# A change to a kernel

A Trainium2 kernel in Tile. Each change is traced through the code before it is run; then its result is given, and at the end why.

## The inputs

From the reference program:

~~~python
D_MODEL = 2048
BATCH = 1
SEQ = 256
DEPTH = 1
HEAD_DIM = 128
N_ATTN_HEADS = 8
ATTN_WIDTH = N_ATTN_HEADS * HEAD_DIM
N_CONV_GROUPS = 8
CONV_CH = N_CONV_GROUPS * HEAD_DIM
MIX_WIDTH = ATTN_WIDTH + CONV_CH
IN_COLS = 3 * ATTN_WIDTH + 2 * CONV_CH
CONV_K = 31
MOBA_BLOCK = 256
MOBA_TOPK = 3
Q_CHUNK = 128
D_FF = -(-8 * D_MODEL // (3 * 256)) * 256
N_MOD = 6
RMS_EPS = 1e-6
LN_EPS = 1e-5
NEG_INF = -1e30
kernel_name = 'hybrid_conv_moba_block'
_drawn_inputs = setup_inputs
def setup_inputs(seed: int = 0) -> dict:
    key = jax.random.key(seed)
    ks = jax.random.split(key, 18)
    def nrm(k, shape, s):
        return jax.random.normal(k, shape, jnp.float32) * s
    L, D = DEPTH, D_MODEL
    return {
        'x': nrm(ks[0], (BATCH, SEQ, D), 1.0),
        'c': nrm(ks[1], (BATCH, D), 1.0),
        'ada_w': nrm(ks[2], (L, D, N_MOD * D), 0.5 * D ** -0.5),
        'ada_b': nrm(ks[3], (L, N_MOD * D), 0.02),
        'mix_pre_g': 1.0 + nrm(ks[4], (L, D), 0.02),
        'mix_post_g': 1.0 + nrm(ks[5], (L, D), 0.02),
        'w_in': nrm(ks[6], (L, D, IN_COLS), D ** -0.5),
        'conv_w': nrm(ks[7], (L, CONV_K, CONV_CH), CONV_K ** -0.5),
        'conv_b': nrm(ks[8], (L, CONV_CH), 0.02),
        'conv_ln_g': 1.0 + nrm(ks[9], (L, CONV_CH), 0.02),
        'conv_ln_b': nrm(ks[10], (L, CONV_CH), 0.02),
        'w_out': nrm(ks[11], (L, MIX_WIDTH, D), MIX_WIDTH ** -0.5),
        'ffn_pre_g': 1.0 + nrm(ks[12], (L, D), 0.02),
        'ffn_post_g': 1.0 + nrm(ks[13], (L, D), 0.02),
        'w_gate': nrm(ks[14], (L, D, D_FF), D ** -0.5),
        'w_up': nrm(ks[15], (L, D, D_FF), D ** -0.5),
        'w_down': nrm(ks[16], (L, D_FF, D), D_FF ** -0.5),
    }
def setup_inputs(seed=0):
    import zlib
    import numpy as np
    out = dict(_drawn_inputs(seed))
    spreads = {}
    factors = {'mix_pre_g': 8.0,
     'mix_post_g': 8.0,
     'conv_b': 21.736,
     'conv_ln_g': 35.452,
     'conv_ln_b': 36.734,
     'ffn_pre_g': 22.328,
     'ffn_post_g': 32.511}
    for name, (base, spread) in spreads.items():
        noise = np.random.default_rng([zlib.crc32(name.encode()), seed]).standard_normal(out[name].shape)
        drawn = base * np.exp(spread * noise) if base else spread * noise
        out[name] = __import__('jax').numpy.asarray(drawn.astype(out[name].dtype))
    for name, factor in factors.items():
        out[name] = (out[name] * factor).astype(out[name].dtype)
    return out
~~~

## The kernel

This version passes the check below. Parts that the changes do not touch are left out, as marked.

~~~python
import heapq
from collections import deque
from contextlib import ExitStack
import concourse.bass as bass
import concourse.tile as tile
from concourse import mybir
from concourse._compat import with_exitstack
from concourse.masks import make_causal_mask, make_identity
F32 = mybir.dt.float32
F32R = mybir.dt.float32r
AF = mybir.ActivationFunctionType
ALU = mybir.AluOpType
AX = mybir.AxisListType
P = 128
D = 2048
NT = 2
KB = 16
NH = 8
AW = 1024
CCH = 1024
CT = 8
TAPS = 31
DFF = 5632
HALO = TAPS - 1
RMS_EPS = 1e-6
LN_EPS = 1e-5
SCALE = 128.0 ** -0.5
NEG = -1e30
SH1, SC1, G1, SH2, SC2, G2 = range(6)
CFG = {
    "raw": 4, "wh": 5, "wl": 4, "t2": 4, "heads": 2, "acc": 2,
    "nw": 2,
    "nact": 0,
    "mode": {SC1: "pppp", SH1: "pppp", G1: "pppp", SC2: "pppp", SH2: "pppp", G2: "dddd"},
    "qkv": ((0, 0, 4), (0, 4, 8), (0, 8, 12), (0, 12, 16)),
    "parts": ((0, 1, 2, 3), (4, 5, 6, 7), (8, 9, 10)),
    "g1_from": 0, "c_from": 0, "g2_from": 8,
}
class Slots:
    def __init__(self, tiles):
        self.free = deque(tiles)
class Buf:
    def __init__(self, pool):
        self.pool, self.t, self.left = pool, None, 0
class Task:
    __slots__ = ("eng", "cost", "prio", "emit", "bufs", "lag", "wait", "succ", "seq", "done")
class Plan:
    HOP = 0.12
    def __init__(self):
        self.tasks = []
        self.wq, self.aq = deque(), deque()
    def add(self, eng, cost, prio, emit, deps=(), bufs=(), lag=0.0):
        t = Task()
        t.eng, t.cost, t.prio, t.emit, t.bufs, t.lag = eng, cost, prio, emit, list(bufs), lag
        t.wait, t.succ, t.seq, t.done = 0, [], len(self.tasks), False
        for d in set(x for x in deps if x is not None):
            d.succ.append(t)
            t.wait += 1
        for b in t.bufs:
            b.left += 1
        self.tasks.append(t)
        return t
    @staticmethod
    def can(t):
        need = {}
        for b in t.bufs:
            if b.t is None:
                need[b.pool] = need.get(b.pool, 0) + 1
        return all(len(p.free) >= n for p, n in need.items())
    def order(self, nw):
        out, events, ready = [], [], {}
        busy = {}
        n = [0]
        state = {"w_out": 0}
        def push(at, kind, t):
            n[0] += 1
            heapq.heappush(events, (at, n[0], kind, t))
        def arm(t, at):
            push(at, "ready", t)
        def start(t, now):
            for b in t.bufs:
                if b.t is None:
                    b.t = b.pool.free.popleft()
            out.append(t)
            busy[t.eng] = True
            push(now + t.cost, "free", t)
            push(now + t.cost + t.lag, "done", t)
        def pick_dma(now):
            w = self.wq[0] if self.wq else None
            a = self.aq[0] if self.aq else None
            a_ok = a is not None and a["t"].wait == 0 and self.can(a["t"])
            w_ok = w is not None and self.can(w["t"])
            ahead = sum(1 for x in state.setdefault("open", []) if not x.done)
# ... lines 94 to 109 left out
        for t in self.tasks:
            ready.setdefault(t.eng, [])
            if t.wait == 0 and t.eng != "DMA":
                arm(t, 0.0)
        now = 0.0
        left = len(self.tasks)
        while True:
            for eng, q in ready.items():
# ... lines 118 to 131 left out
                for h in held:
                    heapq.heappush(q, h)
            if not events:
                break
            now = events[0][0]
            while events and events[0][0] <= now + 1e-9:
                _, _, kind, t = heapq.heappop(events)
                if kind == "ready":
                    heapq.heappush(ready[t.eng], (t.prio, t.seq, t))
                elif kind == "free":
                    busy[t.eng] = False
                else:
                    t.done = True
                    left -= 1
                    for b in t.bufs:
                        b.left -= 1
                        if b.left == 0:
                            b.pool.free.append(b.t)
                    for s in t.succ:
                        s.wait -= 1
                        if s.wait == 0 and s.eng != "DMA":
                            arm(s, now + (0.02 if s.eng == t.eng else self.HOP))
        self.span = now
        if left:
            for e, q in ready.items():
                print(e, [(round(p_, 3), t.emit.__qualname__, [b.t is not None for b in t.bufs]) for p_, _, t in sorted(q)[:4]])
        assert left == 0, "the plan stops with %d tasks left" % left
        return out
class Job:
    def __init__(self, pool, stat, kdeps, evac):
        self.stat, self.kdeps, self.evac = stat, kdeps, evac
        self.ps = [Buf(pool) for _ in range(NT)]
        self.n = 0
@with_exitstack
def block_kernel(ctx, tc, x, c, ada_w, ada_b, mix_pre_g, mix_post_g, w_in, conv_w, conv_b,
                 ln_g, ln_b, w_out, ffn_pre_g, ffn_post_g, w_gate, w_up, w_down, out):
    nc = tc.nc
    ada_w, w_in, w_out, w_gate, w_up, w_down = (w[0] for w in (ada_w, w_in, w_out, w_gate, w_up, w_down))
    x, out, conv_w = x[0], out[0], conv_w[0]
    sb = ctx.enter_context(tc.tile_pool(name="sb", bufs=1))
    pp = ctx.enter_context(tc.tile_pool(name="pp", bufs=1, space=bass.MemoryType.PSUM))
    ctx.enter_context(tc.manual_schedule())
    def sbt(shape, name, dt=F32):
        return sb.tile(shape, dt, name=name)
    raw_pool = Slots([sbt([P, 4, 512], "raw%d" % i) for i in range(CFG["raw"])])
    wh_pool = Slots([sbt([P, 2, 512], "wh%d" % i, F32R) for i in range(CFG["wh"])])
    wl_pool = Slots([sbt([P, 2, 512], "wl%d" % i, F32R) for i in range(CFG["wl"])])
    t2_pool = Slots([sbt([P, 512], "t2_%d" % i) for i in range(CFG["t2"])])
    hd_pool = Slots([sbt([P, 512], "hd%d" % i) for i in range(CFG["heads"])])
    ac_pool = Slots([sbt([P, 512], "ac%d" % i) for i in range(CFG["acc"])])
    br_pool = Slots([sbt([1, 512], "brow")])
    pa_pool = Slots([pp.tile([P, 512], F32, name="pa%d" % i) for i in range(4)])
    pt_pool = Slots([pp.tile([P, 512], F32, name="pt%d" % i) for i in range(4)])
    shapes = {
        "hT": ("A", [P, 2, KB, 256], F32R), "y1": ("A", [P, NT, D], F32), "h2": ("A", [P, 2, KB, 256], F32R),
        "ag": ("AG", [P, NT, 2 * CCH], F32), "prod": ("AG", [P, 2, CT, 256], F32),
        "mixc": ("AG", [P, 2, CT, 256], F32R), "hid0": ("AG", [P, KB, 256], F32R),
        "xt": ("X", [P, NT, D], F32), "mixa": ("X", [P, 2, NH, 256], F32R), "hid1": ("X", [P, KB, 256], F32R),
        "qkv": ("Q", [P, NT, 3 * AW], F32), "y2": ("Q", [P, NT, D], F32),
        "conv": ("CV", [P, CT * (256 + HALO) + CT * 256], F32), "x1": ("CV", [P, NT, D], F32),
    }
    made = {}
    def T(name):
        if name not in made:
            tag, shape, dt = shapes[name]
            made[name] = sb.tile(shape, dt, tag="slot" + tag, name=name)
        return made[name]
# ... lines 199 to 203 left out
    def f32(ap):
        return ap.bitcast(F32)
    def wsrc(w, row, col):
        return w[row:row + 512, col:col + 512].rearrange("(k p) n -> p k n", p=P)
    setf = gain
    rows = setf[:, 0:128]
    r = 0
    col_of = {}
    for name, src, n in (("c", c, 16), ("mpg", mix_pre_g, 16), ("fpg", ffn_pre_g, 16),
                         ("cb", conv_b, 8), ("lg", ln_g, 8), ("lb", ln_b, 8)):
        (nc.sync if name == "c" else nc.gpsimd).dma_start(rows[r:r + n, :], src.rearrange("o (a b) -> (o a) b", b=P))
        col_of[name] = (r, r + n)
        r += n
# ... lines 217 to 219 left out
    ident = sbt([P, P], "ident")
# ... lines 221 to 237 left out
    stats = sbt([P, 64], "stats")
    s1, b1, s2, b2 = (sbt([P, KB], n) for n in ("s1", "b1", "s2", "b2"))
# ... lines 240 to 251 left out
    def gcol(name, i, n=1):
        a = col_of[name][0] + i
        return cols[:, a:a + n]
    plan = Plan()
    add = plan.add
    def act(o, i, f=AF.Copy, **kw):
        return lambda: nc.scalar.activation(get(o), get(i), f, **kw)
    def get(a):
        return a() if callable(a) else a
    def rsqrt_task(dst, src, deps, prio, parts=None):
        if parts is not None:
            deps = [add("DVE", 0.1, prio, lambda: nc.vector.reduce_sum(dst, parts, axis=AX.X), deps)]
            src = dst
        def f():
            nc.gpsimd.tensor_scalar(dst, src, 1.0 / D, RMS_EPS, op0=ALU.mult, op1=ALU.add)
            nc.gpsimd.tensor_tensor(dst, dst, mhalf[:, 0:1], op=ALU.pow)
        return add("POOL", 0.5, prio, f, deps)
    r1, rs1 = [], []
    for t in range(NT):
        def ld(t=t):
            nc.scalar.dma_start(T("xt")[:, t, :], x[P * t:P * t + P, :])
# ... lines 273 to 276 left out
        r1.append(q)
    def ada(m, q, before, after=0, prio=0.5, deps0=()):
        mode = CFG["mode"][m][q]
        acc = Buf(ac_pool)
        ps = Buf(pt_pool) if mode == "p" else None
        prev = None
        for kq in range(4):
            raw = Buf(raw_pool)
            load = add("DMA", 2.92, 0, lambda kq=kq, raw=raw: nc.sync.dma_start(raw.t, wsrc(ada_w, 512 * kq, m * D + 512 * q)), bufs=[raw], lag=2.0)
            plan.aq.append({"t": load, "before": before, "after": after})
            if mode == "p":
                def f(kq=kq, raw=raw):
                    for k in range(4):
                        nc.tensor.matmul(ps.t[32 * k:32 * k + 32, :], cpad[:, 4 * kq + k, :], raw.t[:, k, :],
                                         start=kq == 0, stop=kq == 3, tile_position=(0, 32 * k), skip_group_check=True)
                prev = add("PE", 1.03, prio, f, [load, prev], [raw, ps])
            else:
                def f(kq=kq, raw=raw):
                    for k in range(4):
                        s = cact[:, 4 * kq + k:4 * kq + k + 1]
                        if kq == 0 and k == 0:
                            nc.vector.tensor_scalar(acc.t, raw.t[:, k, :], s, None, op0=ALU.mult)
                        else:
                            nc.vector.scalar_tensor_tensor(acc.t, raw.t[:, k, :], s, acc.t, op0=ALU.mult, op1=ALU.add)
                prev = add("DVE", 2.4, prio, f, [load, prev], [raw, acc])
        if mode == "p":
            prev = add("ACT", 0.55, prio, lambda: nc.scalar.activation(acc.t, ps.t, AF.Copy), [prev], [ps, acc])
        pt = Buf(pt_pool)
        if m in (G1, G2):
            br = Buf(br_pool)
            a = add("POOL", 1.1, prio, lambda: nc.gpsimd.dma_start(br.t, ada_b[:, m * D + 512 * q:m * D + 512 * q + 512]), [prev], [br], lag=2.5)
            a = add("DVE", 0.6, prio, lambda: nc.vector.tensor_add(acc.t[0:1, :], acc.t[0:1, :], br.t), [a], [br, acc])
            a = add("PE", 0.86, prio, lambda: nc.tensor.matmul(pt.t, ones, acc.t, start=True, stop=True), [a], [pt, acc])
            g = gain[:, 512 * q:512 * q + 512]
            return add("DVE", 0.63, prio, lambda: nc.vector.tensor_mul(g, g, pt.t), [a] + list(deps0), [pt])
        def sums():
            for j in range(4):
                nc.tensor.matmul(pt.t[:, j:j + 1], acc.t[:, P * j:P * j + P], ones[:, 0:1], start=True, stop=True)
        a = add("PE", 0.42, prio, sums, [prev], [pt, acc])
        def fin():
            bias = adab[:, 16 * m + 4 * q:16 * m + 4 * q + 4]
            if m in (SH1, SH2):
                dst = b1 if m == SH1 else b2
                nc.vector.tensor_add(dst[:, 4 * q:4 * q + 4], pt.t[:, 0:4], bias)
            else:
                dst, g = (s1, "mpg") if m == SC1 else (s2, "fpg")
                d = dst[:, 4 * q:4 * q + 4]
                nc.vector.tensor_add(d, pt.t[:, 0:4], bias)
                nc.vector.scalar_tensor_tensor(d, d, 1.0, gcol(g, 4 * q, 4), op0=ALU.add, op1=ALU.mult)
        return add("DVE", 0.25, prio, fin, [a], [pt])
    def h_chunk(q, src, dst, rs, rdeps, s, b, sdeps, prio, before):
        xn = []
        for t in range(NT):
            z = Buf(t2_pool)
            a = add("ACT", 0.55, prio, lambda t=t, z=z: nc.scalar.activation(z.t, T(src)[:, t, 512 * q:512 * q + 512], AF.Copy, scale=rs[t]), rdeps + before, [z])
            xn.append((z, a))
        outs = []
        for half in range(2):
            pt, hf = Buf(pt_pool), Buf(t2_pool)
            kb = 4 * q + 2 * half
            def turn(pt=pt, half=half):
                for k in range(2):
                    for t in range(NT):
                        nc.tensor.transpose(pt.t[:, 256 * k + P * t:256 * k + P * t + P],
                                            xn[t][0].t[:, P * (2 * half + k):P * (2 * half + k) + P], ident)
            a = add("PE", 0.45, prio, turn, [xn[0][1], xn[1][1]], [pt, xn[0][0], xn[1][0]])
            def scale(pt=pt, hf=hf, kb=kb):
                for k in range(2):
                    sl = slice(256 * k, 256 * k + 256)
                    nc.vector.tensor_scalar(hf.t[:, sl], pt.t[:, sl], s[:, kb + k:kb + k + 1], b[:, kb + k:kb + k + 1], op0=ALU.mult, op1=ALU.add)
            def high(pt=pt, kb=kb):
                for k in range(2):
                    nc.scalar.activation(T(dst)[:, 0, kb + k, :], pt.t[:, 256 * k:256 * k + 256], AF.Identity,
                                         bias=b[:, kb + k:kb + k + 1], scale=s[:, kb + k:kb + k + 1])
            e1 = add("ACT", 0.8, prio, high, [a] + sdeps, [pt])
            e2 = add("DVE", 0.9, prio, scale, [a] + sdeps, [pt, hf])
            e3 = add("DVE", 0.6, prio, lambda hf=hf, kb=kb: nc.vector.tensor_sub(
                T(dst)[:, 1, kb:kb + 2, :], hf.t.rearrange("p (k n) -> p k n", k=2), f32(T(dst)[:, 0, kb:kb + 2, :])), [e1, e2], [hf])
            outs.append([e1, e3])
        return outs
    last_mm = [None]
    nw = [0]
    def weights(w, row0, col, kbs, job):
        for i in range(0, len(kbs), 4):
            raw = Buf(raw_pool)
            load = add("DMA", 2.92, 0, lambda raw=raw, i=i: nc.sync.dma_start(raw.t, wsrc(w, row0 + P * kbs[i], col)), bufs=[raw], lag=2.0)
            for u in range(2):
                wh, wl = Buf(wh_pool), Buf(wl_pool)
                p = 1.0 + 1e-4 * nw[0]
                a = add("ACT", 0.95, p, lambda raw=raw, u=u, wh=wh: nc.scalar.activation(wh.t, raw.t[:, 2 * u:2 * u + 2, :], AF.Copy), [load], [raw, wh])
                b = add("DVE", 1.135, p, lambda raw=raw, u=u, wh=wh, wl=wl: nc.vector.tensor_sub(wl.t, raw.t[:, 2 * u:2 * u + 2, :], f32(wh.t)), [a], [raw, wh, wl])
                ks = kbs[i + 2 * u:i + 2 * u + 2]
                fin = i + 4 >= len(kbs) and u == 1
                first = job.n == 0
                job.n += 1
                def mm(ks=ks, wh=wh, wl=wl, first=first, fin=fin):
                    for j, kb in enumerate(ks):
                        for t in range(NT):
                            hi, lo = job.stat(kb, t)
                            st, en = first and j == 0, fin and j == 1
                            nc.tensor.matmul(job.ps[t].t, hi, wh.t[:, j, :], start=st, stop=False)
                            nc.tensor.matmul(job.ps[t].t, hi, wl.t[:, j, :], start=False, stop=False)
                            nc.tensor.matmul(job.ps[t].t, lo, wh.t[:, j, :], start=False, stop=en)
                deps = [b, last_mm[0]]
                for kb in ks:
                    deps += job.kdeps(kb)
                last_mm[0] = add("PE", 2.6, 3.0, mm, deps, [wh, wl] + job.ps)
            plan.wq.append({"t": load, "i": nw[0], "end": b})
            nw[0] += 1
        if job.evac is not None:
            return job.evac(job, last_mm[0])
    H1 = {}
    def stat(name):
        return lambda kb, t: (T(name)[:, 0, kb, P * t:P * t + P], T(name)[:, 1, kb, P * t:P * t + P])
    h_stat, h2_stat = stat("hT"), stat("h2")
    def h1_deps(kb):
        return H1[kb // 4][(kb % 4) // 2]
    def put(dst, job, last, first, prio=0.0):
        ts = []
        for t in range(NT):
            if first:
                ts.append(add("ACT", 0.55, prio, lambda t=t: nc.scalar.activation(dst(t), job.ps[t].t, AF.Copy), [last], [job.ps[t]]))
            else:
                ts.append(add("DVE", 0.63, prio, lambda t=t: nc.vector.tensor_add(dst(t), dst(t), job.ps[t].t), [last], [job.ps[t]]))
        return ts
    AGD = {}
    U = {}
    def ag_evac(q, kind, j):
        def f(job, last):
            AGD[kind, j] = put(lambda t: T("ag")[:, t, CCH * kind + 512 * j:CCH * kind + 512 * j + 512], job, last, q == 0)
            if q == 3 and kind == 1:
                glu(j)
        return f
    def glu(j):
        us = []
        for t in range(NT):
            def part(kind, t=t):
                return T("ag")[:, t, CCH * kind + 512 * j:CCH * kind + 512 * j + 512]
            e = add("ACT", 0.55, 0.3, lambda part=part: nc.scalar.activation(part(1), part(1), AF.Sigmoid), [AGD[1, j][t]])
            us.append(add("DVE", 0.6, 0.3, lambda part=part: nc.vector.tensor_mul(part(0), part(0), part(1)), [e, AGD[0, j][t]]))
        for pair in range(2):
            pt = Buf(pt_pool)
            ct = 4 * j + 2 * pair
            def turn(pt=pt, ct=ct):
                for k in range(2):
                    for t in range(NT):
                        nc.tensor.transpose(pt.t[:, 256 * k + P * t:256 * k + P * t + P], T("ag")[:, t, P * (ct + k):P * (ct + k) + P], ident)
            a = add("PE", 0.45, 0.3, turn, us, [pt])
            U[ct] = U[ct + 1] = add("ACT", 0.55, 0.3, lambda pt=pt, ct=ct: nc.scalar.activation(
                upad[:, ct:ct + 2, HALO:], pt.t.rearrange("p (k n) -> p k n", k=2), AF.Copy), [a], [pt])
    def conv():
        nv = CT - CFG["nact"]
        prev = {}
        for g0 in (0, 4):
# ... lines 431 to 434 left out
                def f(i=i, g0=g0, g1=g1):
                    for k in range(g0, g1):
                        w = taps[:, k, i:i + 1]
                        if i == 0:
                            nc.vector.tensor_scalar(cacc[:, k, :], upad[:, k, 0:256], w, gcol("cb", k), op0=ALU.mult, op1=ALU.add)
                        else:
                            nc.vector.scalar_tensor_tensor(cacc[:, k, :], upad[:, k, i:i + 256], w, cacc[:, k, :], op0=ALU.mult, op1=ALU.add)
# ... lines 442 to 448 left out
                def sc(i=i):
                    for k in range(nv, CT):
                        w = taps[:, k, i:i + 1]
                        if i == 0:
                            nc.scalar.activation(cacc[:, k, :], upad[:, k, 0:256], AF.Identity, bias=gcol("cb", k), scale=w)
                        else:
                            nc.scalar.activation(T("prod")[:, i % 2, k, :], upad[:, k, i:i + 256], AF.Copy, scale=w)
                a = add("ACT", 0.4 * CFG["nact"], 5.0 + 0.001 * i, sc, us + [pv[i % 2]])
                if i:
                    pa = add("DVE", 0.28 * CFG["nact"] + 0.07, 5.0 + 0.001 * i, lambda i=i: nc.vector.tensor_add(
                        cacc[:, nv:], cacc[:, nv:], T("prod")[:, i % 2, nv:]), [a, pa])
# ... lines 460 to 464 left out
    def wide(ap, n):
        return ap.unsqueeze(1).to_broadcast([P, n, 256])
    MIXC = {}
    def layer_norm(cdone):
        pr_ = 0.4
        pairs = [slice(2 * i, 2 * i + 2) for i in range(CT // 2)]
        pm = Buf(pt_pool)
        def mean():
            for t in range(CT):
                nc.tensor.matmul(pm.t[:, 0:256], lnavg, cacc[:, t, :], start=t == 0, stop=t == CT - 1)
# ... lines 475 to 477 left out
            b = add("DVE", 0.63, pr_, lambda pr=pr: nc.vector.tensor_sub(cacc[:, pr], cacc[:, pr], wide(pm.t[:, 0:256], 2)), [a], [pm])
# ... lines 479 to 481 left out
        def var():
            for k in range(CT):
                for t in range(NT):
                    nc.tensor.matmul(pv[t].t[:, 0:1], lnt[:, k, P * t:P * t + P], lnavg[:, 0:1], start=k == 0, stop=k == CT - 1)
        a = add("PE", 1.0, pr_, var, sq, pv)
        def veps():
            for t in range(NT):
                nc.vector.tensor_scalar(v[:, t:t + 1], pv[t].t[:, 0:1], LN_EPS, None, op0=ALU.add)
# ... lines 490 to 492 left out
        def spread():
            for t in range(NT):
                nc.tensor.matmul(pb.t[:, P * t:P * t + P], v[:, t:t + 1].to_broadcast([P, P]), ident, start=True, stop=True)
# ... lines 496 to 498 left out
            m = add("DVE", 0.63, pr_, lambda pr=pr: nc.vector.tensor_mul(cacc[:, pr], cacc[:, pr], wide(pb.t[:, 0:256], 2)), [b], [pb])
            def silu(pr=pr):
                for t in range(pr.start, pr.stop):
                    nc.scalar.activation(lnt[:, t, :], cacc[:, t, :], AF.Silu, bias=gcol("lb", t), scale=gcol("lg", t))
            s = add("ACT", 1.0, pr_, silu, [m, a])
            h = add("DVE", 0.35, pr_, lambda pr=pr: nc.vector.tensor_copy(T("mixc")[:, 0, pr], lnt[:, pr]), [s])
            l = add("DVE", 0.6, pr_, lambda pr=pr: nc.vector.tensor_sub(T("mixc")[:, 1, pr], lnt[:, pr], f32(T("mixc")[:, 0, pr])), [h])
# ... lines 506 to 508 left out
    QKV = {}
    MIXA = {}
    def qkv_evac(kind, j, first, fin):
        def f(job, last):
            QKV[kind, j] = put(lambda t: T("qkv")[:, t, AW * kind + 512 * j:AW * kind + 512 * j + 512], job, last, first)
            if fin and kind == 2:
                for h in range(4):
                    attention(4 * j + h)
        return f
    def attention(h):
        pr_ = 0.6 + 0.01 * h
# ... lines 520 to 523 left out
        pt = [Buf(pt_pool) for _ in range(4)]
        def qk():
            for kind in range(2):
                for t in range(NT):
                    nc.tensor.transpose(pt[0].t[:, 256 * kind + P * t:256 * kind + P * t + P], T("qkv")[:, t, AW * kind + o:AW * kind + o + P], ident)
        a = add("PE", 0.45, pr_, qk, QKV[0, j] + QKV[1, j], [pt[0], z])
        a = add("ACT", 0.55, pr_, lambda: nc.scalar.activation(z.t, pt[0].t, AF.Copy), [a], [pt[0], z])
        def score():
            nc.tensor.matmul(pt[1].t[:, 0:128], z.t[:, 0:128], z.t[:, 256:384], start=True, stop=True)
            nc.tensor.matmul(pt[1].t[:, 128:384], z.t[:, 128:256], z.t[:, 256:512], start=True, stop=True)
        a = add("PE", 0.66, pr_, score, [a], [pt[1], z])
        def stat():
            p = pt[1].t
            for s in (0, 256):
                nc.vector.tensor_add(p[:, s:s + P], p[:, s:s + P], mask)
            nc.vector.reduce_max(mx[:, 0:1], p[:, 0:128], axis=AX.X)
            nc.vector.reduce_max(mx[:, 1:2], p[:, 128:384], axis=AX.X)
            nc.vector.tensor_scalar(mx[:, 0:2], mx[:, 0:2], -SCALE, None, op0=ALU.mult)
        b = add("DVE", 1.4, pr_, stat, [a], [pt[1]])
        def exp():
            nc.scalar.activation(z.t[:, 0:128], pt[1].t[:, 0:128], AF.Exp, bias=mx[:, 0:1], scale=SCALE, accum_out=mx[:, 2:3])
            nc.scalar.activation(z.t[:, 128:384], pt[1].t[:, 128:384], AF.Exp, bias=mx[:, 1:2], scale=SCALE, accum_out=mx[:, 3:4])
        b = add("ACT", 0.8, pr_, exp, [b], [pt[1], z])
        b = add("DVE", 0.1, pr_, lambda: nc.vector.reciprocal(mx[:, 2:4], mx[:, 2:4]), [b])
        def norm():
            nc.scalar.activation(z.t[:, 0:128], z.t[:, 0:128], AF.Copy, scale=mx[:, 2:3])
            nc.scalar.activation(z.t[:, 128:384], z.t[:, 128:384], AF.Copy, scale=mx[:, 3:4])
        b = add("ACT", 0.7, pr_, norm, [b], [z])
        def turn():
            for i in range(3):
                nc.tensor.transpose(pt[2].t[:, P * i:P * i + P], z.t[:, P * i:P * i + P], ident)
        b = add("PE", 0.35, pr_, turn, [b], [z, pt[2]])
        b = add("ACT", 0.45, pr_, lambda: nc.scalar.activation(z.t[:, 0:384], pt[2].t[:, 0:384], AF.Copy), [b], [z, pt[2]])
        def pv():
            v = [T("qkv")[:, t, 2 * AW + o:2 * AW + o + P] for t in range(NT)]
            p = pt[3].t
            nc.tensor.matmul(p[:, 0:128], v[0], z.t[:, 0:128], start=True, stop=True)
            nc.tensor.matmul(p[:, 128:256], v[0], z.t[:, 128:256], start=True, stop=False)
            nc.tensor.matmul(p[:, 128:256], v[1], z.t[:, 256:384], start=False, stop=True)
        b = add("PE", 0.66, pr_, pv, [b] + QKV[2, j], [z, pt[3]])
        h1 = add("ACT", 0.33, pr_, lambda: nc.scalar.activation(T("mixa")[:, 0, h, :], pt[3].t[:, 0:256], AF.Copy), [b], [pt[3]])
        h2 = add("DVE", 0.35, pr_, lambda: nc.vector.tensor_sub(T("mixa")[:, 1, h, :], pt[3].t[:, 0:256], f32(T("mixa")[:, 0, h, :])), [h1], [pt[3]])
        MIXA[h] = [h1, h2]
    def mix_stat(kb, t):
        m = T("mixa") if kb < NH else T("mixc")
        return m[:, 0, kb % NH, P * t:P * t + P], m[:, 1, kb % NH, P * t:P * t + P]
    def mix_deps(kb):
        return MIXA[kb] if kb < NH else MIXC[kb - NH]
    YD = {}
    def y_evac(y, part, cg, fin, base, gdep):
        def f(job, last):
            def d(t):
                return T(y)[:, t, 512 * cg:512 * cg + 512]
            put_ = put(d, job, last, part == 0)
            if not fin:
                return
            for t in range(NT):
                o = base + 4 * t + cg
                a = add("ACT", 0.55, 0.1, lambda t=t, o=o: nc.scalar.activation(job.ps[t].t, d(t), AF.Square, accum_out=stats[:, o:o + 1]), [put_[t]], [job.ps[t]])
                b = add("DVE", 0.6, 0.15, lambda t=t: nc.vector.tensor_mul(d(t), d(t), gain[:, 512 * cg:512 * cg + 512]), [a, gdep[cg]])
                YD[t, cg] = (a, b)
        return f
    def hid_stat(kb, t):
        return T("hid0")[:, kb, P * t:P * t + P], T("hid1")[:, kb, P * t:P * t + P]
    HID = {}
    GATE = {}
    def gate_evac(g):
        def f(job, last):
            GATE[g] = []
            for t in range(NT):
                z = Buf(t2_pool)
                a = add("ACT", 0.55, 0.0, lambda t=t, z=z: nc.scalar.activation(z.t, job.ps[t].t, AF.Silu), [last], [job.ps[t], z])
                GATE[g].append((z, a))
        return f
    def up_evac(g, slot):
        def f(job, last):
            HID[slot] = []
            for t in range(NT):
                z, ga = GATE[g][t]
                a = add("DVE", 0.63, 0.0, lambda t=t, z=z: nc.vector.tensor_mul(z.t, z.t, job.ps[t].t), [last, ga], [job.ps[t], z])
                pt = Buf(pt_pool)
                def turn(z=z, pt=pt):
                    for k in range(4):
                        nc.tensor.transpose(pt.t[:, P * k:P * k + P], z.t[:, P * k:P * k + P], ident)
                a = add("PE", 0.45, 0.3, turn, [a], [z, pt])
                def part(s, t=t):
                    return T("hid%d" % s)[:, 4 * slot:4 * slot + 4, P * t:P * t + P]
                h = add("ACT", 0.55, 0.2, lambda pt=pt, part=part: nc.scalar.activation(part(0), pt.t.rearrange("p (k n) -> p k n", k=4), AF.Copy), [a], [pt])
                l = add("DVE", 0.63, 0.2, lambda pt=pt, part=part: nc.vector.tensor_sub(part(1), pt.t.rearrange("p (k n) -> p k n", k=4), f32(part(0))), [h], [pt])
                HID[slot] += [h, l]
        return f
    for q in range(4):
        sd = [ada(SC1, q, nw[0]), ada(SH1, q, nw[0])]
        H1[q] = h_chunk(q, "xt", "hT", r1, rs1, s1, b1, sd, 0.5, sum(H1[q - 1], []) if q else [])
        ks = list(range(4 * q, 4 * q + 4))
        for j in range(2):
            for kind in range(2):
                weights(w_in, 0, 3 * AW + CCH * kind + 512 * j, ks, Job(pa_pool, h_stat, h1_deps, ag_evac(q, kind, j)))
        for j, k0, k1 in CFG["qkv"]:
            if k1 == 4 * q + 4:
                for kind in range(3):
                    weights(w_in, 0, AW * kind + 512 * j, list(range(k0, k1)),
                            Job(pa_pool, h_stat, h1_deps, qkv_evac(kind, j, k0 == 0, k1 == KB)))
    cdone = conv()
    lends = layer_norm(cdone)
    def load_gain(src, deps):
        return add("POOL", 1.1, 0.6, lambda: nc.gpsimd.dma_start(gain, bass.AP(tensor=src.tensor, offset=src.offset, ap=[[0, P], [1, D]])), deps, lag=6.0)
    x1l = [add("POOL", 1.1, 0.5, lambda t=t: nc.gpsimd.dma_start(T("x1")[:, t, :], x[P * t:P * t + P, :]), lends, lag=6.0) for t in range(NT)]
    js = sorted(set(range(2)) - set(j for j, _, k1 in CFG["qkv"] if k1 == KB))
    for j in js:
        for kind in range(3):
            weights(w_in, 0, AW * kind + 512 * j, list(range(KB)), Job(pa_pool, h_stat, h1_deps, qkv_evac(kind, j, True, True)))
    n1 = nw[0]
    nout = 16
    gl = load_gain(mix_post_g, [])
    G1D = [ada(G1, q, n1 + 8, CFG["g1_from"], 1.5, [gl]) for q in range(4)]
    S2D = [[ada(SC2, q, n1 + nout, CFG["c_from"], 1.6), ada(SH2, q, n1 + nout, CFG["c_from"], 1.6)] for q in range(4)]
    for ks, part in ((range(0, 4), 0), (range(4, 8), 1), (range(8, 16), 2)):
        for cg in range(4):
            weights(w_out, 0, 512 * cg, list(ks), Job(pa_pool, mix_stat, mix_deps, y_evac("y1", part, cg, part == 2, 40, G1D)))
    r2, rs2 = [], []
    for t in range(NT):
        q, q2 = stats[:, 4 + t:5 + t], stats[:, 6 + t:7 + t]
        rr = rsqrt_task(q, None, [YD[t, cg][0] for cg in range(4)], 0.1, stats[:, 40 + 4 * t:44 + 4 * t])
        sqs = []
        for i in range(4):
            sl = slice(512 * i, 512 * i + 512)
            a = add("DVE", 0.6, 0.1, lambda t=t, sl=sl, q=q: nc.vector.scalar_tensor_tensor(T("x1")[:, t, sl], T("y1")[:, t, sl], q, T("x1")[:, t, sl], op0=ALU.mult, op1=ALU.add), [rr, YD[t, i][1]] + x1l)
            o = 48 + 4 * t + i
            sqs.append(add("ACT", 0.55, 0.1, lambda t=t, sl=sl, o=o: nc.scalar.activation(T("y1")[:, t, sl], T("x1")[:, t, sl], AF.Square, accum_out=stats[:, o:o + 1]), [a]))
        rs2.append(rsqrt_task(q2, None, sqs, 0.1, stats[:, 48 + 4 * t:52 + 4 * t]))
        r2.append(q2)
    H2 = {}
    for q in range(4):
        H2[q] = h_chunk(q, "x1", "h2", r2, rs2, s2, b2, S2D[q], 0.2 + 0.01 * q, sum(H2[q - 1], []) if q else [])
    def h2_deps(kb):
        return H2[kb // 4][(kb % 4) // 2]
    gl = load_gain(ffn_post_g, [YD[k][1] for k in list(YD)])
    G2D = [ada(G2, q, 10 ** 6, nw[0] + CFG["g2_from"], 6.0, [gl]) for q in range(4)]
    YD.clear()
    for p, gs in enumerate(CFG["parts"]):
        for slot, g in enumerate(gs):
            weights(w_gate, 0, 512 * g, list(range(KB)), Job(pa_pool, h2_stat, h2_deps, gate_evac(g)))
            weights(w_up, 0, 512 * g, list(range(KB)), Job(pa_pool, h2_stat, h2_deps, up_evac(g, slot)))
        for cg in range(4):
            weights(w_down, 512 * gs[0], 512 * cg, list(range(4 * len(gs))),
                    Job(pa_pool, hid_stat, lambda kb: HID[kb // 4], y_evac("y2", p, cg, p == len(CFG["parts"]) - 1, 48, G2D)))
    for t in range(NT):
        q = stats[:, 56 + t:57 + t]
        rr = rsqrt_task(q, None, [YD[t, cg][0] for cg in range(4)], 0.1, stats[:, 48 + 4 * t:52 + 4 * t])
        for i in range(4):
            sl = slice(512 * i, 512 * i + 512)
            def fin(t=t, sl=sl, q=q):
                nc.vector.scalar_tensor_tensor(T("x1")[:, t, sl], T("y2")[:, t, sl], q, T("x1")[:, t, sl], op0=ALU.mult, op1=ALU.add)
                nc.sync.dma_start(out[P * t:P * t + P, sl], T("x1")[:, t, sl])
            add("DVE", 0.6, 0.1, fin, [rr, YD[t, i][1]])
    for t in plan.order(CFG["nw"]):
        t.emit()
    CFG["span"] = plan.span
_INS = ['x', 'c', 'ada_w', 'ada_b', 'mix_pre_g', 'mix_post_g', 'w_in', 'conv_w', 'conv_b', 'conv_ln_g',
        'conv_ln_b', 'w_out', 'ffn_pre_g', 'ffn_post_g', 'w_gate', 'w_up', 'w_down']
_OUTS = [((1, 256, 2048), 'float32')]
def kernel(**inputs):
# ... lines 687 to 690 left out
    from concourse.bass_utils import run_bass_kernel_spmd as _run
    nc = _bacc.Bacc("TRN2", target_bir_lowering=False, num_devices=1)
    arrays, args = {}, []
    for name in _INS:
        a = _np.ascontiguousarray(inputs[name])
        arrays[f"in_{name}_dram"] = a
        args.append(nc.dram_tensor(f"in_{name}_dram", a.shape, _mybir.dt.from_np(a.dtype), kind="ExternalInput").ap())
    for i, (shape, dtype) in enumerate(_OUTS):
        dt = _mybir.dt.from_np(_np.dtype(dtype))
        args.append(nc.dram_tensor(f"out_{i}_dram", shape, dt, kind="ExternalOutput").ap())
    with _tile.TileContext(nc) as tc:
        block_kernel(tc, *args)
    r = _run(nc, [arrays], core_ids=[0])
    got = tuple(r.results[0][f"out_{i}_dram"] for i in range(len(_OUTS)))
    return got[0]
~~~

## The check

Each version is built for the chip and then run in the instruction-level simulator with its race detector on. The run must end, and the outputs must be finite and agree with the reference within bounds. A version can fail by a data race, a semaphore race, a deadlock, NaN or inf, wrong values, a read of memory that it has not written, or a refusal by the build. The simulator fills memory that was never written with NaN and refuses most reads of bytes that still belong to an earlier tile. Tile gives a tile its slot at its first write; tiles of one tag take their slots in the order in which the code first writes them, while other ready work may be reordered; a deadlock over slots is found when the kernel is built.

## Change 1, to the kernel above

~~~diff
--- before.py
+++ after.py
@@ -30,7 +30,7 @@
 CFG = {
     "raw": 4, "wh": 5, "wl": 4, "t2": 4, "heads": 2, "acc": 2,
     "nw": 2,
-    "nact": 0,
+    "nact": 0, "stagger": 4,
     "mode": {SC1: "pppp", SH1: "pppp", G1: "pppp", SC2: "pppp", SH2: "pppp", G2: "dddd"},
     "qkv": ((0, 0, 4), (0, 4, 8), (0, 8, 12), (0, 12, 16)),
     "parts": ((0, 1, 2, 3), (4, 5, 6, 7), (8, 9, 10)),
@@ -161,7 +161,6 @@
     def __init__(self, pool, stat, kdeps, evac):
         self.stat, self.kdeps, self.evac = stat, kdeps, evac
         self.ps = [Buf(pool) for _ in range(NT)]
-        self.n = 0
 @with_exitstack
 def block_kernel(ctx, tc, x, c, ada_w, ada_b, mix_pre_g, mix_post_g, w_in, conv_w, conv_b,
                  ln_g, ln_b, w_out, ffn_pre_g, ffn_post_g, w_gate, w_up, w_down, out):
@@ -183,7 +182,9 @@
     pa_pool = Slots([pp.tile([P, 512], F32, name="pa%d" % i) for i in range(4)])
     pt_pool = Slots([pp.tile([P, 512], F32, name="pt%d" % i) for i in range(4)])
     shapes = {
-        "hT": ("A", [P, 2, KB, 256], F32R), "y1": ("A", [P, NT, D], F32), "h2": ("A", [P, 2, KB, 256], F32R),
+        "h0": ("A0", [P, KB, 256], F32R), "h1": ("A1", [P, KB, 256], F32R),
+        "y1_0": ("A0", [P, D], F32), "y1_1": ("A1", [P, D], F32),
+        "h2_0": ("A0", [P, 2, KB, P], F32R), "h2_1": ("A1", [P, 2, KB, P], F32R),
         "ag": ("AG", [P, NT, 2 * CCH], F32), "prod": ("AG", [P, 2, CT, 256], F32),
         "mixc": ("AG", [P, 2, CT, 256], F32R), "hid0": ("AG", [P, KB, 256], F32R),
         "xt": ("X", [P, NT, D], F32), "mixa": ("X", [P, 2, NH, 256], F32R), "hid1": ("X", [P, KB, 256], F32R),
@@ -324,7 +325,7 @@
                 nc.vector.tensor_add(d, pt.t[:, 0:4], bias)
                 nc.vector.scalar_tensor_tensor(d, d, 1.0, gcol(g, 4 * q, 4), op0=ALU.add, op1=ALU.mult)
         return add("DVE", 0.25, prio, fin, [a], [pt])
-    def h_chunk(q, src, dst, rs, rdeps, s, b, sdeps, prio, before):
+    def h_chunk(q, src, rs, rdeps, s, b, sdeps, prio, before):
         xn = []
         for t in range(NT):
             z = Buf(t2_pool)
@@ -346,17 +347,17 @@
                     nc.vector.tensor_scalar(hf.t[:, sl], pt.t[:, sl], s[:, kb + k:kb + k + 1], b[:, kb + k:kb + k + 1], op0=ALU.mult, op1=ALU.add)
             def high(pt=pt, kb=kb):
                 for k in range(2):
-                    nc.scalar.activation(T(dst)[:, 0, kb + k, :], pt.t[:, 256 * k:256 * k + 256], AF.Identity,
+                    nc.scalar.activation(T("h0")[:, kb + k, :], pt.t[:, 256 * k:256 * k + 256], AF.Identity,
                                          bias=b[:, kb + k:kb + k + 1], scale=s[:, kb + k:kb + k + 1])
             e1 = add("ACT", 0.8, prio, high, [a] + sdeps, [pt])
             e2 = add("DVE", 0.9, prio, scale, [a] + sdeps, [pt, hf])
             e3 = add("DVE", 0.6, prio, lambda hf=hf, kb=kb: nc.vector.tensor_sub(
-                T(dst)[:, 1, kb:kb + 2, :], hf.t.rearrange("p (k n) -> p k n", k=2), f32(T(dst)[:, 0, kb:kb + 2, :])), [e1, e2], [hf])
+                T("h1")[:, kb:kb + 2, :], hf.t.rearrange("p (k n) -> p k n", k=2), f32(T("h0")[:, kb:kb + 2, :])), [e1, e2], [hf])
             outs.append([e1, e3])
         return outs
-    last_mm = [None]
     nw = [0]
-    def weights(w, row0, col, kbs, job):
+    def weights(w, row0, col, kbs, job, stagger=0):
+        units = []
         for i in range(0, len(kbs), 4):
             raw = Buf(raw_pool)
             load = add("DMA", 2.92, 0, lambda raw=raw, i=i: nc.sync.dma_start(raw.t, wsrc(w, row0 + P * kbs[i], col)), bufs=[raw], lag=2.0)
@@ -365,39 +366,41 @@
                 p = 1.0 + 1e-4 * nw[0]
                 a = add("ACT", 0.95, p, lambda raw=raw, u=u, wh=wh: nc.scalar.activation(wh.t, raw.t[:, 2 * u:2 * u + 2, :], AF.Copy), [load], [raw, wh])
                 b = add("DVE", 1.135, p, lambda raw=raw, u=u, wh=wh, wl=wl: nc.vector.tensor_sub(wl.t, raw.t[:, 2 * u:2 * u + 2, :], f32(wh.t)), [a], [raw, wh, wl])
-                ks = kbs[i + 2 * u:i + 2 * u + 2]
-                fin = i + 4 >= len(kbs) and u == 1
-                first = job.n == 0
-                job.n += 1
-                def mm(ks=ks, wh=wh, wl=wl, first=first, fin=fin):
-                    for j, kb in enumerate(ks):
-                        for t in range(NT):
-                            hi, lo = job.stat(kb, t)
-                            st, en = first and j == 0, fin and j == 1
-                            nc.tensor.matmul(job.ps[t].t, hi, wh.t[:, j, :], start=st, stop=False)
-                            nc.tensor.matmul(job.ps[t].t, hi, wl.t[:, j, :], start=False, stop=False)
-                            nc.tensor.matmul(job.ps[t].t, lo, wh.t[:, j, :], start=False, stop=en)
-                deps = [b, last_mm[0]]
-                for kb in ks:
-                    deps += job.kdeps(kb)
-                last_mm[0] = add("PE", 2.6, 3.0, mm, deps, [wh, wl] + job.ps)
+                units.append((kbs[i + 2 * u:i + 2 * u + 2], wh, wl, b))
             plan.wq.append({"t": load, "i": nw[0], "end": b})
             nw[0] += 1
-        if job.evac is not None:
-            return job.evac(job, last_mm[0])
+        n = len(units)
+        order = [(u, t) for u in range(n - stagger) for t in range(NT)]
+        order += [(u, t) for t in range(NT) for u in range(n - stagger, n)]
+        last = [None] * NT
+        for u, t in order:
+            ks, wh, wl, b = units[u]
+            def mm(u=u, t=t, ks=ks, wh=wh, wl=wl):
+                for j, kb in enumerate(ks):
+                    hi, lo = job.stat(kb, t)
+                    nc.tensor.matmul(job.ps[t].t, hi, wh.t[:, j, :], start=u == 0 and j == 0, stop=False)
+                    nc.tensor.matmul(job.ps[t].t, hi, wl.t[:, j, :], start=False, stop=False)
+                    nc.tensor.matmul(job.ps[t].t, lo, wh.t[:, j, :], start=False, stop=u == n - 1 and j == 1)
+            deps = [b, last[t]]
+            for kb in ks:
+                deps += job.kdeps(kb, t)
+            last[t] = add("PE", 1.3, 3.0, mm, deps, [wh, wl, job.ps[t]])
+        job.evac(job, last)
     H1 = {}
-    def stat(name):
-        return lambda kb, t: (T(name)[:, 0, kb, P * t:P * t + P], T(name)[:, 1, kb, P * t:P * t + P])
-    h_stat, h2_stat = stat("hT"), stat("h2")
-    def h1_deps(kb):
+    def h_stat(kb, t):
+        return T("h0")[:, kb, P * t:P * t + P], T("h1")[:, kb, P * t:P * t + P]
+    def h2_stat(kb, t):
+        h = T("h2_%d" % t)
+        return h[:, 0, kb, :], h[:, 1, kb, :]
+    def h1_deps(kb, t):
         return H1[kb // 4][(kb % 4) // 2]
     def put(dst, job, last, first, prio=0.0):
         ts = []
         for t in range(NT):
             if first:
-                ts.append(add("ACT", 0.55, prio, lambda t=t: nc.scalar.activation(dst(t), job.ps[t].t, AF.Copy), [last], [job.ps[t]]))
+                ts.append(add("ACT", 0.55, prio, lambda t=t: nc.scalar.activation(dst(t), job.ps[t].t, AF.Copy), [last[t]], [job.ps[t]]))
             else:
-                ts.append(add("DVE", 0.63, prio, lambda t=t: nc.vector.tensor_add(dst(t), dst(t), job.ps[t].t), [last], [job.ps[t]]))
+                ts.append(add("DVE", 0.63, prio, lambda t=t: nc.vector.tensor_add(dst(t), dst(t), job.ps[t].t), [last[t]], [job.ps[t]]))
         return ts
     AGD = {}
     U = {}
@@ -567,13 +570,17 @@
     def mix_stat(kb, t):
         m = T("mixa") if kb < NH else T("mixc")
         return m[:, 0, kb % NH, P * t:P * t + P], m[:, 1, kb % NH, P * t:P * t + P]
-    def mix_deps(kb):
+    def mix_deps(kb, t):
         return MIXA[kb] if kb < NH else MIXC[kb - NH]
     YD = {}
+    def y1(t):
+        return T("y1_%d" % t)
+    def y2(t):
+        return T("y2")[:, t, :]
     def y_evac(y, part, cg, fin, base, gdep):
         def f(job, last):
             def d(t):
-                return T(y)[:, t, 512 * cg:512 * cg + 512]
+                return y(t)[:, 512 * cg:512 * cg + 512]
             put_ = put(d, job, last, part == 0)
             if not fin:
                 return
@@ -592,15 +599,15 @@
             GATE[g] = []
             for t in range(NT):
                 z = Buf(t2_pool)
-                a = add("ACT", 0.55, 0.0, lambda t=t, z=z: nc.scalar.activation(z.t, job.ps[t].t, AF.Silu), [last], [job.ps[t], z])
+                a = add("ACT", 0.55, 0.0, lambda t=t, z=z: nc.scalar.activation(z.t, job.ps[t].t, AF.Silu), [last[t]], [job.ps[t], z])
                 GATE[g].append((z, a))
         return f
     def up_evac(g, slot):
         def f(job, last):
-            HID[slot] = []
+            HID[slot] = [None] * NT
             for t in range(NT):
                 z, ga = GATE[g][t]
-                a = add("DVE", 0.63, 0.0, lambda t=t, z=z: nc.vector.tensor_mul(z.t, z.t, job.ps[t].t), [last, ga], [job.ps[t], z])
+                a = add("DVE", 0.63, 0.0, lambda t=t, z=z: nc.vector.tensor_mul(z.t, z.t, job.ps[t].t), [last[t], ga], [job.ps[t], z])
                 pt = Buf(pt_pool)
                 def turn(z=z, pt=pt):
                     for k in range(4):
@@ -610,11 +617,11 @@
                     return T("hid%d" % s)[:, 4 * slot:4 * slot + 4, P * t:P * t + P]
                 h = add("ACT", 0.55, 0.2, lambda pt=pt, part=part: nc.scalar.activation(part(0), pt.t.rearrange("p (k n) -> p k n", k=4), AF.Copy), [a], [pt])
                 l = add("DVE", 0.63, 0.2, lambda pt=pt, part=part: nc.vector.tensor_sub(part(1), pt.t.rearrange("p (k n) -> p k n", k=4), f32(part(0))), [h], [pt])
-                HID[slot] += [h, l]
+                HID[slot][t] = [h, l]
         return f
     for q in range(4):
         sd = [ada(SC1, q, nw[0]), ada(SH1, q, nw[0])]
-        H1[q] = h_chunk(q, "xt", "hT", r1, rs1, s1, b1, sd, 0.5, sum(H1[q - 1], []) if q else [])
+        H1[q] = h_chunk(q, "xt", r1, rs1, s1, b1, sd, 0.5, sum(H1[q - 1], []) if q else [])
         ks = list(range(4 * q, 4 * q + 4))
         for j in range(2):
             for kind in range(2):
@@ -640,24 +647,47 @@
     S2D = [[ada(SC2, q, n1 + nout, CFG["c_from"], 1.6), ada(SH2, q, n1 + nout, CFG["c_from"], 1.6)] for q in range(4)]
     for ks, part in ((range(0, 4), 0), (range(4, 8), 1), (range(8, 16), 2)):
         for cg in range(4):
-            weights(w_out, 0, 512 * cg, list(ks), Job(pa_pool, mix_stat, mix_deps, y_evac("y1", part, cg, part == 2, 40, G1D)))
+            weights(w_out, 0, 512 * cg, list(ks), Job(pa_pool, mix_stat, mix_deps, y_evac(y1, part, cg, part == 2, 40, G1D)),
+                    CFG["stagger"] if part == 2 and cg == 3 else 0)
     r2, rs2 = [], []
     for t in range(NT):
         q, q2 = stats[:, 4 + t:5 + t], stats[:, 6 + t:7 + t]
-        rr = rsqrt_task(q, None, [YD[t, cg][0] for cg in range(4)], 0.1, stats[:, 40 + 4 * t:44 + 4 * t])
+        pr_ = 0.1 + 0.01 * t
+        rr = rsqrt_task(q, None, [YD[t, cg][0] for cg in range(4)], pr_, stats[:, 40 + 4 * t:44 + 4 * t])
         sqs = []
         for i in range(4):
             sl = slice(512 * i, 512 * i + 512)
-            a = add("DVE", 0.6, 0.1, lambda t=t, sl=sl, q=q: nc.vector.scalar_tensor_tensor(T("x1")[:, t, sl], T("y1")[:, t, sl], q, T("x1")[:, t, sl], op0=ALU.mult, op1=ALU.add), [rr, YD[t, i][1]] + x1l)
+            a = add("DVE", 0.66, pr_, lambda t=t, sl=sl, q=q: nc.vector.scalar_tensor_tensor(T("x1")[:, t, sl], y1(t)[:, sl], q, T("x1")[:, t, sl], op0=ALU.mult, op1=ALU.add), [rr, YD[t, i][1]] + x1l)
             o = 48 + 4 * t + i
-            sqs.append(add("ACT", 0.55, 0.1, lambda t=t, sl=sl, o=o: nc.scalar.activation(T("y1")[:, t, sl], T("x1")[:, t, sl], AF.Square, accum_out=stats[:, o:o + 1]), [a]))
-        rs2.append(rsqrt_task(q2, None, sqs, 0.1, stats[:, 48 + 4 * t:52 + 4 * t]))
+            sqs.append(add("ACT", 0.61, pr_, lambda t=t, sl=sl, o=o: nc.scalar.activation(y1(t)[:, sl], T("x1")[:, t, sl], AF.Square, accum_out=stats[:, o:o + 1]), [a]))
+        rs2.append(rsqrt_task(q2, None, sqs, pr_, stats[:, 48 + 4 * t:52 + 4 * t]))
         r2.append(q2)
     H2 = {}
+    def h2_chunk(q, t, prio, before):
+        z, pt, hf = Buf(t2_pool), Buf(pt_pool), Buf(t2_pool)
+        a = add("ACT", 0.6, prio, lambda: nc.scalar.activation(z.t, T("x1")[:, t, 512 * q:512 * q + 512], AF.Copy, scale=r2[t]), [rs2[t]] + before, [z])
+        def turn():
+            for k in range(4):
+                nc.tensor.transpose(pt.t[:, P * k:P * k + P], z.t[:, P * k:P * k + P], ident)
+        a = add("PE", 0.45, prio, turn, [a], [z, pt])
+        ks = [(k, slice(P * k, P * k + P), s2[:, 4 * q + k:4 * q + k + 1], b2[:, 4 * q + k:4 * q + k + 1]) for k in range(4)]
+        def high():
+            for k, sl, s, b in ks:
+                nc.scalar.activation(T("h2_%d" % t)[:, 0, 4 * q + k, :], pt.t[:, sl], AF.Identity, bias=b, scale=s)
+        def scale():
+            for k, sl, s, b in ks:
+                nc.vector.tensor_scalar(hf.t[:, sl], pt.t[:, sl], s, b, op0=ALU.mult, op1=ALU.add)
+        def low():
+            o = T("h2_%d" % t)[:, 0:2, 4 * q:4 * q + 4, :]
+            nc.vector.tensor_sub(o[:, 1], hf.t.rearrange("p (k n) -> p k n", k=4), f32(o[:, 0]))
+        e1 = add("ACT", 1.4, prio, high, [a] + S2D[q], [pt])
+        e2 = add("DVE", 1.3, prio, scale, [a] + S2D[q], [pt, hf])
+        e3 = add("DVE", 0.6, prio, low, [e1, e2], [hf])
+        return [e1, e3]
     for q in range(4):
-        H2[q] = h_chunk(q, "x1", "h2", r2, rs2, s2, b2, S2D[q], 0.2 + 0.01 * q, sum(H2[q - 1], []) if q else [])
-    def h2_deps(kb):
-        return H2[kb // 4][(kb % 4) // 2]
+        H2[q] = [h2_chunk(q, t, 0.2 + 0.01 * q + 0.001 * t, H2[q - 1][t] if q else []) for t in range(NT)]
+    def h2_deps(kb, t):
+        return H2[kb // 4][t]
     gl = load_gain(ffn_post_g, [YD[k][1] for k in list(YD)])
     G2D = [ada(G2, q, 10 ** 6, nw[0] + CFG["g2_from"], 6.0, [gl]) for q in range(4)]
     YD.clear()
@@ -667,14 +697,15 @@
             weights(w_up, 0, 512 * g, list(range(KB)), Job(pa_pool, h2_stat, h2_deps, up_evac(g, slot)))
         for cg in range(4):
             weights(w_down, 512 * gs[0], 512 * cg, list(range(4 * len(gs))),
-                    Job(pa_pool, hid_stat, lambda kb: HID[kb // 4], y_evac("y2", p, cg, p == len(CFG["parts"]) - 1, 48, G2D)))
+                    Job(pa_pool, hid_stat, lambda kb, t: HID[kb // 4][t], y_evac(y2, p, cg, p == len(CFG["parts"]) - 1, 48, G2D)),
+                    CFG["stagger"] if p == len(CFG["parts"]) - 1 and cg == 3 else 0)
     for t in range(NT):
         q = stats[:, 56 + t:57 + t]
         rr = rsqrt_task(q, None, [YD[t, cg][0] for cg in range(4)], 0.1, stats[:, 48 + 4 * t:52 + 4 * t])
         for i in range(4):
             sl = slice(512 * i, 512 * i + 512)
             def fin(t=t, sl=sl, q=q):
-                nc.vector.scalar_tensor_tensor(T("x1")[:, t, sl], T("y2")[:, t, sl], q, T("x1")[:, t, sl], op0=ALU.mult, op1=ALU.add)
+                nc.vector.scalar_tensor_tensor(T("x1")[:, t, sl], y2(t)[:, sl], q, T("x1")[:, t, sl], op0=ALU.mult, op1=ALU.add)
                 nc.sync.dma_start(out[P * t:P * t + P, sl], T("x1")[:, t, sl])
             add("DVE", 0.6, 0.1, fin, [rr, YD[t, i][1]])
     for t in plan.order(CFG["nw"]):
~~~

### Trace

1. The diff, in order.
- CFG gains `"stagger": 4`, and `Job.n` goes.
- Tag A (`hT`, `y1`, `h2`) becomes tags A0 (`h0`, `y1_0`, `h2_0`) and A1 (`h1`, `y1_1`, `h2_1`).
- `h_chunk` loses `dst` and writes `h0`/`h1`.
- `weights` collects units, then emits one matmul task per (unit, t). The `last_mm` chain across jobs is gone; a chain per job and t replaces it.
- The kdeps take `t`. `put`, `gate_evac` and `up_evac` wait on `last[t]`, and `HID[slot]` becomes a list per t.
- `y_evac` takes a function for y. The x1 stage gets per-t priorities.
- `h2_chunk` (t2, pt, `h2_t`) replaces the second use of `h_chunk`.
- The last `w_out` job and the last `w_down` job are staggered.

2. Space. Old slot A is 2*16*256*4 = 32768 bytes per partition. A0 is max(16*256*4 = 16384, 2048*4 = 8192, 2*16*128*4 = 16384) = 16384, and A1 is the same. The sum is again 32768, so there is no growth.

3. Shapes. `h0[:, kb + k, :]` is [128,256] from `pt.t[:, 256*k:...]`. `h1[:, kb:kb+2, :]` is [128,2,256], matching the rearranged `hf`. In `h2_chunk`, `pt.t[:, sl]` is [128,128] into `h2_t[:, 0, 4q+k, :]`, and `o[:, 1]` is [128,4,128], matching `hf` with k=4. The top indices are kb = 15 and 4*3+3 = 15. `h2_stat` returns [128,128] F32R operands, both written as F32R by ScalarE and VectorE. Each operand is in reach of its engine.

4. Unit order. For q=0 ag jobs, kbs = [0..3], n = 2, stagger 0: order (0,0),(0,1),(1,0),(1,1). For `w_out` part 2 cg 3, kbs = 8..15, n = 4, stagger 4: the first list is empty, then t=0 u=0..3, then t=1 u=0..3. For the last `w_down`, 12 kbs give n = 6: units 0,1 for both t, then 2..5 for t=0, then 2..5 for t=1. Every (u,t) occurs once.

5. Do start and stop remain right? `start=u == 0 and j == 0` is on the first hi*wh only; `stop=u == n - 1 and j == 1` is on the last lo*wh. The dependency `last[t]` keeps u rising within one t. The two t accumulate in separate `pa` tiles of 512 fp32, one bank each. The Trainium skill's PSUM page says a `first_mm` clears bits over its own 2 KiB bank, so interleaving t=0 and t=1 disturbs neither.

6. Can the stagger starve the weight buffers? The four trailing units hold four `wl` and four `wh` at most; the pools have 4 and 5. `(u0, t1)` depends on `b`, `last[1]` = None and kdeps, not on t=0 tasks, so it can run and release `wl` without waiting. For n = 6, units 0 and 1 drain under the plain order. No cycle forms.

7. Does losing `last_mm` let a later job overtake? Matmul tasks all have prio 3.0 and tie on seq. The splits have prio `1.0 + 1e-4 * nw[0]`, so an earlier load is favoured. A later unit can pass one that waits on kdeps, and each waiting unit holds a `wl`. For `w_out` part 1 with heads 6,7 late: cg0 u1, cg1 u1 and so on wait. `pa` has four slots, so cg0 and cg1 fill it, and waiting units soon hold all four `wl`. Part 2 cannot complete before part 1, so Square in the `fin` branch sees the finished sums. Attention needs pt and hd, not `wl` or `pa`, so the waiters are released.

8. Is `hid0`/`hid1` of part 1 written before `w_down` of part 0 has read it? Both use one tile, made once. `up_evac` for g=4 needs eight gate units and eight up units, queued behind all four `w_down` jobs. If HID[3] is late, cg0 u6,u7 and cg1 u6,u7 hold all four `wl`, so no gate unit enters. After HID[3], lower seq goes first. The reads are therefore emitted before the overwrites, and Tile orders the bytes.

9. Tag handover h0 to y1_0 and h1 to y1_1. Last readers are the j=1 V job's matmuls. First writers are the part 0 `put` copies, after both units of `w_out` cg 0. The V units were split earlier, their H1 dependencies were met long before, their `ps` were taken at u0, and their seq is lower. So they are emitted first and the slot can be released.

10. Tag handover y1_t to h2_t. The first write of `h2_t` is `high`, after `a`, which waits on `rs2[t]`; that waits on all four `sqs` of t, the Squares that write `y1(t)[:, sl]`. Each Square follows the x1 update, which follows `YD[t, i][1]`. Every access to y1_t comes before that, and `h2_0` does not touch slot A1, where t=1 may still work. The split tags are what make the per-t overlap legal.

11. Does t=0 in the FFN outrun t=1 and write `hid0` over `mixc`? The first `hid0` write needs gate 0 and up 0 for t=0, 16 units. Each unit keeps its `wl` until t=1 has run, with four slots, so t=1 must advance, needing `rs2[1]` and hence every `w_out` matmul of t=1; t=0 matmuls are behind `rs2[0]`. The same argument covers `mixa` under `hid1`.

12. t2 slots (4). An h2 chunk takes one z and later one hf; z leaves after the transpose. Chunks of one t are chained by `before`, so two t use at most four. Gate results hold two per g until the up evacuation, which takes no new t2 slot. Gate 0 cannot finish for t=0 while t=1 chunks are outstanding, by step 11, so no wait ring appears.

13. Dependencies of `h2_chunk`: `high` and `scale` wait on `S2D[q]`, which writes s2 and b2 columns 4q..4q+3, the ones read. `low` waits on e1 and e2. ScalarE and VectorE both read one pt bank; the skill's PSUM page calls such overlapping reads a collision, but Tile serializes two engines on one bank. `h2_deps` returns both e1 and e3 of that t.

14. Per-t HID: `part(s,t)` writes token columns `P*t`, and `hid_stat(kb,t)` reads exactly those, with `HID[kb // 4][t]` = [h, l]. Stats columns stay 40..47, 48..55, 4..7 and 56..57 within 64.

15. Left-out names: the r1 lines and parts of conv, attention, layer_norm, order and pick_dma are not printed; whether one names `hT` cannot be seen and is not assumed.

16. Weighing: no printed line breaks. The riskiest new access is the `h2_0` write into slot A0 while t=1 of y1 still works, closed by `[rs2[t]] + before` and the separate tags. The loss of the global chain is held by seq order and the four `wl` slots. The forecast is a pass, with residual doubt over the unseen plan order.

Verdict before the run: it passes the check (chance of passing: 85 in 100).

### Result

The version passed the check.

## Why change 1 passed

A near version deadlocked:

~~~text
DeadlockException: Deadlock detected!
Tile h2_3084 (needed by I-3085, InstActivation from kernel.py::668) is waiting for a slot of tag 'slotA' of pool 'sb' (bufs=1); all of that tag's slots are held by y1_2350.
If the tiles on a line above must be live at the same time, raise bufs= for their tag or give some of them another tag.
  line 724, in kernel: with _tile.TileContext(nc) as tc:
~~~

From that version to this one (the hunks that bear on the fault; 6 others are left out):

~~~diff
--- before.py
+++ after.py
@@ -183,5 +183,7 @@
     pt_pool = Slots([pp.tile([P, 512], F32, name="pt%d" % i) for i in range(4)])
     shapes = {
-        "hT": ("A", [P, 2, KB, 256], F32R), "y1": ("A", [P, NT, D], F32), "h2": ("A", [P, 2, KB, 256], F32R),
+        "h0": ("A0", [P, KB, 256], F32R), "h1": ("A1", [P, KB, 256], F32R),
+        "y1_0": ("A0", [P, D], F32), "y1_1": ("A1", [P, D], F32),
+        "h2_0": ("A0", [P, 2, KB, P], F32R), "h2_1": ("A1", [P, 2, KB, P], F32R),
         "ag": ("AG", [P, NT, 2 * CCH], F32), "prod": ("AG", [P, 2, CT, 256], F32),
         "mixc": ("AG", [P, 2, CT, 256], F32R), "hid0": ("AG", [P, KB, 256], F32R),
@@ -386,7 +388,9 @@
         job.evac(job, last)
     H1 = {}
-    def stat(name):
-        return lambda kb, t: (T(name)[:, 0, kb, P * t:P * t + P], T(name)[:, 1, kb, P * t:P * t + P])
-    h_stat, h2_stat = stat("hT"), stat("h2")
+    def h_stat(kb, t):
+        return T("h0")[:, kb, P * t:P * t + P], T("h1")[:, kb, P * t:P * t + P]
+    def h2_stat(kb, t):
+        h = T("h2_%d" % t)
+        return h[:, 0, kb, :], h[:, 1, kb, :]
     def h1_deps(kb, t):
         return H1[kb // 4][(kb % 4) // 2]
@@ -570,8 +574,12 @@
         return MIXA[kb] if kb < NH else MIXC[kb - NH]
     YD = {}
+    def y1(t):
+        return T("y1_%d" % t)
+    def y2(t):
+        return T("y2")[:, t, :]
     def y_evac(y, part, cg, fin, base, gdep):
         def f(job, last):
             def d(t):
-                return T(y)[:, t, 512 * cg:512 * cg + 512]
+                return y(t)[:, 512 * cg:512 * cg + 512]
             put_ = put(d, job, last, part == 0)
             if not fin:
@@ -650,7 +658,7 @@
         for i in range(4):
             sl = slice(512 * i, 512 * i + 512)
-            a = add("DVE", 0.66, pr_, lambda t=t, sl=sl, q=q: nc.vector.scalar_tensor_tensor(T("x1")[:, t, sl], T("y1")[:, t, sl], q, T("x1")[:, t, sl], op0=ALU.mult, op1=ALU.add), [rr, YD[t, i][1]] + x1l)
+            a = add("DVE", 0.66, pr_, lambda t=t, sl=sl, q=q: nc.vector.scalar_tensor_tensor(T("x1")[:, t, sl], y1(t)[:, sl], q, T("x1")[:, t, sl], op0=ALU.mult, op1=ALU.add), [rr, YD[t, i][1]] + x1l)
             o = 48 + 4 * t + i
-            sqs.append(add("ACT", 0.61, pr_, lambda t=t, sl=sl, o=o: nc.scalar.activation(T("y1")[:, t, sl], T("x1")[:, t, sl], AF.Square, accum_out=stats[:, o:o + 1]), [a]))
+            sqs.append(add("ACT", 0.61, pr_, lambda t=t, sl=sl, o=o: nc.scalar.activation(y1(t)[:, sl], T("x1")[:, t, sl], AF.Square, accum_out=stats[:, o:o + 1]), [a]))
         rs2.append(rsqrt_task(q2, None, sqs, pr_, stats[:, 48 + 4 * t:52 + 4 * t]))
         r2.append(q2)
@@ -666,10 +674,10 @@
         def high():
             for k, sl, s, b in ks:
-                nc.scalar.activation(T("h2")[:, 0, 4 * q + k, P * t:P * t + P], pt.t[:, sl], AF.Identity, bias=b, scale=s)
+                nc.scalar.activation(T("h2_%d" % t)[:, 0, 4 * q + k, :], pt.t[:, sl], AF.Identity, bias=b, scale=s)
         def scale():
             for k, sl, s, b in ks:
                 nc.vector.tensor_scalar(hf.t[:, sl], pt.t[:, sl], s, b, op0=ALU.mult, op1=ALU.add)
         def low():
-            o = T("h2")[:, 0:2, 4 * q:4 * q + 4, P * t:P * t + P]
+            o = T("h2_%d" % t)[:, 0:2, 4 * q:4 * q + 4, :]
             nc.vector.tensor_sub(o[:, 1], hf.t.rearrange("p (k n) -> p k n", k=4), f32(o[:, 0]))
         e1 = add("ACT", 1.4, prio, high, [a] + S2D[q], [pt])
~~~

The place most likely to break is the handover from y1 to h2. The stagger and the per-`t` chain `[rs2[t]] + before` let the h2 chunks of `t=0` be planned while `t=1` still has y1 work. In the near version both halves of y1 were one tile and both halves of h2 another, in the single slot of tag `slotA`. Its message says that h2, needed by the InstActivation I-3085, waits while y1 holds that slot. The printed activation that first writes h2 is `high`, likely for `t=0`. The later y1 access is not named; it is likely `t=1` work emitted after that activation, for example a Square on the same engine, which then could not run to release y1.

The passing version gives each half its own tag: `"y1_0": ("A0", ...)`, `"y1_1": ("A1", ...)`, `"h2_0"`, `"h2_1"`. The first write of `h2_0` now needs only y1_0 released. Every access to y1_0 precedes `rs2[0]`: the x1 update waits on `YD[t, i][1]`, and the Squares in `sqs` feed `rs2`. Tag A1 can stay with y1_1 meanwhile.

The deciding rule is in the message and the statement of the check: a tag with one slot holds one tile until all that tile's accesses are done, and Tile finds the cycle while building.

On a chip. No chip run of this version is shown, and a pass in the simulator leaves that open.

The trace in hindsight. The forecast was right. Step 10 decided it: it followed every y1_t access to `rs2[t]` and said that the split tags make the overlap legal, which the near version's message confirms.

Step 12 is false where it says "Gate 0 cannot finish for t=0 while t=1 chunks are outstanding". Gate 0 has 8 units and `wl` has 4 slots, so units 4 to 7 may still await `t=1`; only units 0 to 3, hence chunks 0 and 1 of `t=1`, must be done. Chunks 2 and 3 may be outstanding. The four t2 slots still suffice, since a chunk holds one at a time.

Steps 7, 8 and 9 lean on the ready-task picking in `order`, partly left out. The pass settles step 15's doubt about an unseen `hT`.

To carry over. When a change lets one half of a tile's work run ahead of the other, check for each single-slot tag that the next tile's first write comes after every access to the tile it replaces, both halves included.
